# A change to a kernel

A Trainium2 kernel in raw Bass. Each change is traced through the code before it is run; then its result is given, and at the end why.

## The inputs

From the reference program:

~~~python
D_MODEL = 1024
BATCH = 1
SEQ = 256
DEPTH = 2
GRID_W = 64
CTX_LEN = 256
HEAD_DIM = 64
ATTN_SCALE = HEAD_DIM ** -0.5
NA_HEADS = 8
NA_WIDTH = NA_HEADS * HEAD_DIM
WIN_ROWS = 8
WIN_COLS = 16
QCOL_BLK = 16
KCOL_BAND = QCOL_BLK + WIN_COLS
POOL_WINDOWS = (2, 4, 8, 16)
POOL_GROUPS = 4
POOL_GW = 128
POOL_WIDTH = POOL_GROUPS * POOL_GW
SWA_HEADS = 8
SWA_KV_HEADS = 2
SWA_GROUP = SWA_HEADS // SWA_KV_HEADS
SWA_WIDTH = SWA_HEADS * HEAD_DIM
SWA_KV_WIDTH = SWA_KV_HEADS * HEAD_DIM
SWA_WINDOW = 128
SWA_BLK = 128
ROPE_THETA = 10000.0
ROPE_AXIS_DIM = HEAD_DIM // 2
N_BRANCHES = 3
BRANCH_W = 512
IN_DIM = 3 * NA_WIDTH + POOL_WIDTH + SWA_WIDTH + 2 * SWA_KV_WIDTH + N_BRANCHES * D_MODEL
N_GROUPS = 4
EXP_PER_GROUP = 8
N_EXPERTS = N_GROUPS * EXP_PER_GROUP
TOP_K = 2
D_EXPERT = 512
MOE_BLK = 128
N_MOD = 6
NORM_EPS = 1e-6
NEG_INF = -1e30
kernel_name = 'hybrid_natten_pool_swa_hmoe_dit'
_drawn_inputs = setup_inputs
def setup_inputs(seed: int = 0) -> dict:
    key = jax.random.key(seed)
    ks = jax.random.split(key, 23)
    f32 = jnp.float32
    def nrm(k, shape, std):
        return jax.random.normal(k, shape, f32) * std
    D = D_MODEL
    return {
        'x': nrm(ks[0], (BATCH, SEQ, D), 1.0),
        'c': nrm(ks[1], (BATCH, D), 1.0),
        'ctx': nrm(ks[2], (BATCH, CTX_LEN, D), 1.0),
        'c_ctx': nrm(ks[3], (D,), 1.0),
        'w_mod': nrm(ks[4], (DEPTH, D, N_MOD * D), D ** -0.5),
        'b_mod': nrm(ks[5], (DEPTH, N_MOD * D), 0.02),
        'norm1_g': 1.0 + nrm(ks[6], (DEPTH, D), 0.02),
        'norm2_g': 1.0 + nrm(ks[7], (DEPTH, D), 0.02),
        'w_in': nrm(ks[8], (DEPTH, D, IN_DIM), D ** -0.5),
        'rpb_a': nrm(ks[9], (DEPTH, NA_HEADS, 2 * WIN_ROWS - 1, 2 * WIN_COLS - 1), 0.5),
        'w_pool': nrm(ks[10], (DEPTH, POOL_GROUPS, POOL_GW, POOL_GW), POOL_GW ** -0.5),
        'pool_scale': 1.0 + nrm(ks[11], (DEPTH, POOL_WIDTH), 0.1),
        'sink_c': nrm(ks[12], (DEPTH, SWA_HEADS), 1.0),
        'w_branch': nrm(ks[13], (DEPTH, N_BRANCHES, BRANCH_W, D), BRANCH_W ** -0.5),
        'w_out': nrm(ks[14], (DEPTH, D, D), D ** -0.5),
        'w_router_group': nrm(ks[15], (DEPTH, D, N_GROUPS), D ** -0.5),
        'b_router_group': nrm(ks[16], (DEPTH, N_GROUPS), 0.01),
        'w_router_expert': nrm(ks[17], (DEPTH, D, N_EXPERTS), D ** -0.5),
        'b_router_expert': nrm(ks[18], (DEPTH, N_EXPERTS), 0.01),
        'w_exp_gate': nrm(ks[19], (DEPTH, N_EXPERTS, D, D_EXPERT), D ** -0.5),
        'w_exp_up': nrm(ks[20], (DEPTH, N_EXPERTS, D, D_EXPERT), D ** -0.5),
        'w_exp_down': nrm(ks[21], (DEPTH, N_EXPERTS, D_EXPERT, D), D_EXPERT ** -0.5),
        'final_g': 1.0 + nrm(ks[22], (D,), 0.02),
    }
def setup_inputs(seed=0):
    import zlib
    import numpy as np
    out = dict(_drawn_inputs(seed))
    spreads = {}
    factors = {'sink_c': 8.0, 'b_router_expert': 4.341, 'final_g': 8.031, 'b_router_group': 2.904}
    for name, (base, spread) in spreads.items():
        noise = np.random.default_rng([zlib.crc32(name.encode()), seed]).standard_normal(out[name].shape)
        drawn = base * np.exp(spread * noise) if base else spread * noise
        out[name] = jnp.asarray(drawn.astype(out[name].dtype))
    for name, factor in factors.items():
        out[name] = (out[name] * factor).astype(out[name].dtype)
    return out
~~~

## The kernel

This version passes the check below. Parts that the changes do not touch are left out, as marked.

~~~python
from contextlib import ExitStack
import concourse.bass as bass
from concourse import mybir
F32 = mybir.dt.float32
F32R = mybir.dt.float32r
BF16 = mybir.dt.bfloat16
I32 = mybir.dt.int32
U32 = mybir.dt.uint32
ALU = mybir.AluOpType
ACT = mybir.ActivationFunctionType
AX = mybir.AxisListType.X
P = 128
D = 1024
KC = D // P
SEQ = 256
NTOK = 2 * SEQ
DEPTH = 2
HD = 64
SBUF_TOP = 229344
HEADS = 8
ROWS, GW = 4, 64
SCALE = HD ** -0.5
IN_TILES = 5888 // P
COLS = {"aq": 0, "ak": 4, "av": 8, "u": 12, "cq": 16, "ck": 20, "cv": 21, "g": 22}
N_MOD = 6
MB = 384
MOD_BLOCKS, MBC = N_MOD * D // MB, MB // P
FIRST_MODS = -(-2 * D // MB)
WEIGHT_SLOTS = 6
DMA_SCRATCH = 4096
EPS = 1e-6
NEG = -1e30
RPB_REPEATS = GW + 1
NG, EPG = 4, 8
NE = NG * EPG
FE = 512
BLK = 64
HALF = BLK // 2
MORE = 32
AHEAD = 4
PAIRS = NE // 2
AHEAD_PAIRS = 1
LATENT, CONTEXT = slice(0, SEQ), slice(SEQ, NTOK)
CONST_COLS = {"ident": 128, "rot": 128, "mean": 128, "cos": 256, "sin": 256, "colok": 64, "colneg": 64,
# ... lines 45 to 49 left out
NCONST = _at
class Signal:
    def __init__(self, sem, counts):
        self.sem, self.counts, self.n, self.seen = sem, counts, 0, {}
    def tick(self, *step, by=1):
        self.n += by
        self.seen[step] = self.n
        return by
    def at(self, *step):
        return self.counts[step] if self.counts else 1
def mixer_jobs(l):
    both = l == 0
# ... lines 62 to 102 left out
def hybrid_block(nc, t, out, counts=None):
    signals = {}
    y_rows = nc.dram_tensor("y_rows", (3 * NTOK + BLK, D), F32).ap()
    ctx = ExitStack()
    with ctx:
        def sb(name, shape, dt=F32):
            return ctx.enter_context(nc.sbuf_tensor(name, shape, dt))
        def signal(name):
            s = Signal(ctx.enter_context(nc.semaphore(name)), counts and counts[name])
            signals[name] = s
            return s
        def placed(name, shape, at, dt=F32):
            return nc.alloc_sbuf_tensor_at(name, shape, dt, offset=at)
        MOE_AT = SBUF_TOP - 96 * 1024
        ARENA_AT = MOE_AT - 46 * 1024
        HT_AT = ARENA_AT - 4 * KC * NTOK
        WS_AT = HT_AT - WEIGHT_SLOTS * 4 * D
        xt = sb("xt", [P, KC, NTOK])
        ht = placed("ht", [P, KC, NTOK], HT_AT)
        arena = placed("arena", [P, 46 * 256], ARENA_AT)
        moe = placed("moe", [P, 96 * 256], MOE_AT)
        ws = placed("ws", [P, WEIGHT_SLOTS, 8, P], WS_AT)
        aux = sb("aux", [P, 4, 512])
        mrow = sb("mrow", [P, 512])
        ident, rot, mean_w = sb("ident", [P, P]), sb("rot", [P, P]), sb("mean_w", [P, P])
        cos, sin = sb("cos", [P, SEQ]), sb("sin", [P, SEQ])
        colok, colneg = sb("colok", [P, GW]), sb("colneg", [P, GW])
        edge = sb("edge", [P, 4, 16])
        small = sb("small", [P, 32])
        tri_b, ones_b = sb("tri_b", [P, P], BF16), sb("ones_b", [P, P], BF16)
        cond = sb("cond", [P, KC, 32])
        colv = sb("colv", [P, 144])
        modv = sb("modv", [P, DEPTH, 2, N_MOD * KC])
        gain = sb("gain", [P, 2, 2, KC])
        half_gate = sb("half_gate", [P, 2, KC])
        sink, minus_sink = sb("sink", [P, DEPTH, HEADS]), sb("minus_sink", [P, DEPTH, HEADS])
        wr = sb("wr", [P, KC, NG + NE])
        br = sb("br", [P, NG + NE])
        stat = sb("stat", [P, 2, 16])
        eps = sb("eps", [P, 1])
        route_w = sb("route_w", [P, 2, 4])
        dest = sb("dest", [P, 2, 4], U32)
        slots1 = sb("slots1", [P, NTOK])
        n_of = sb("n_of", [1, NE], I32)
        start_of = sb("start_of", [1, NE], I32)
        ps = ctx.enter_context(nc.psum_tensor("ps", [P, 8, 512], F32))
        def part(base, kib, size, *dims, dt=F32):
            v = base[:, int(kib * 256):int((kib + size) * 256)]
            if dt is not F32:
                v = v.bitcast(dt)
            if len(dims) == 2:
                v = v.rearrange("p (a b) -> p a b", b=dims[1])
            if len(dims) == 3:
                v = v.rearrange("p (a b c) -> p a b c", b=dims[1], c=dims[2])
            return v
# ... lines 158 to 172 left out
        xs_o, xg_o = aux[0:MORE, 2:4, :].rearrange("p a b -> p (a b)"), part(arena, 44, 1)
        sq_tile = [part(arena, 32 + 4 * i, 4, KC, P) for i in range(2)]
        yg = [[part(base, at + 8 * i + 4 * k, 4) for k in range(2)] for base, at in ((arena, 16), (moe, 48)) for i in range(2)]
        act_g, act_g_o = aux[:, 0, 0:256], aux[:, 1, 0:P]
# ... lines 177 to 200 left out
        ck_raw, rt0, rt1 = prob[0][:, 0, :], prob[0][:, 1, 0:SEQ], prob[0][:, 1, SEQ:]
        sq, rs = [aux[:, i, :] for i in range(3)], aux[:, 3, :]
        swa = aux[:, 3, :].rearrange("p (q k) -> p q k", q=2)
        aux_flat = aux[:, :, :].rearrange("p a b -> p (a b)")
        pad = [aux_flat[:, i * 544:(i + 1) * 544].rearrange("p (s n) -> p s n", s=2) for i in range(2)]
        bias = [aux[:, i, :].rearrange("p (q r k) -> p q r k", q=2, r=ROWS) for i in range(4)]
        tile_bank, score_bank = [ps[:, i, :] for i in range(2)], ps[:, 2:4, :]
        prob_bank = ps[:, 4:6, :].rearrange("p b (k q) -> p (b k) q", q=SEQ)
        pv_bank, misc = ps[:, 6, :], ps[:, 7, :]
# ... lines 210 to 227 left out
        def gu_slot(e):
            return 2 * e if e < 2 else 1 - e % 2
        def gu_loads(slot, before=NE):
            return sum(gu_slot(e) == slot for e in range(before))
        def mod_place(i):
            return i if i < FIRST_MODS else i % 2
        def width(l):
            return NTOK if l == 0 else SEQ
        def streams(l):
            return [(0, LATENT), (1, CONTEXT)] if l == 0 else [(0, LATENT)]
        def kt_of(kind, h):
            return (ck[HD * (h % 2):HD * (h % 2) + HD, h // 4, :] if kind == "c"
                    else ak[HD * (h % 2):HD * (h % 2) + HD, h // 2, :])
        def q_of(kind):
            return cq if kind == "c" else aq
        def v_of(kind, h, tile):
            return (cv[:, tile, HD * (h // 4):HD * (h // 4) + HD] if kind == "c"
                    else av[:, tile, HD * h:HD * h + HD])
# ... lines 246 to 269 left out
        def plan_banks():
            order = [("in", c) for c in range(KC)]
            for l in range(DEPTH):
                for j in mixer_jobs(l):
                    if j[0] == "tile":
                        order.append((l,) + j[1:])
                    if j[0] == "pool":
                        order += [(l, "pool", gr) for gr in range(4)]
                order += [(l, "g2", n) for n in range(KC)] + [(l, "wo", n) for n in range(KC)]
            return {step: i % 2 for i, step in enumerate(order)}
# ... lines 280 to 289 left out
        def high_part(i):
            return w_first if i in firsts else w_hi[:, i % 2]
        def ws_release(l, job):
            if job[0] == "tile":
                return g["tile_done"], (l, job[1], job[2])
            if job[0] == "pool":
                return g["pool_done"], (l, 3)
            if job[0] == "g2":
                return g["gate_done"], (l, job[1])
            if job[0] == "wb" and job[1] == 0 and l == 0:
                return g["branches_ab"], (l, job[2])
            if job[0] == "wb":
                return g["branch_done"], (l, job[2])
            return g["out_done"], (l, job[1])
        block = ctx.enter_context(nc.Block())
        @block.sync
        def _(sp):
            def const(name, dst):
                a, b = CONST_AT[name]
                sp.dma_start(dst, t["consts"][:, a:b]).then_inc(g["consts_in"].sem, g["consts_in"].tick(name, by=16))
# ... lines 310 to 317 left out
            a, b = CONST_AT["mean"]
            sp.dma_start(mean_w[:, :], t["consts"][:, a:b]).then_inc(g["mean_in"].sem, g["mean_in"].tick(by=16))
            sp.dma_start(vec_rows[0:96, 0, :], t["b_mod"].rearrange("l (a p) -> (l a) p", p=P)) \
                .then_inc(g["vecs_in"].sem, g["vecs_in"].tick(0, by=16))
# ... lines 322 to 329 left out
            def load_mod(l, n):
                i = len(mods)
                mods.append((l, n))
                if i >= FIRST_MODS:
                    last = i - FIRST_MODS if i < FIRST_MODS + 2 else i - 2
                    sp.wait_ge(g["modp_done"].sem, g["modp_done"].at(*mods[last]))
                at = mod_place(i)
                sp.dma_start(mw[at], t["w_mod"][l, n]).then_inc(mw_in[at].sem, mw_in[at].tick(l, n, by=16))
            def load_gate_up(e_src, slot, pieces=range(4)):
                for i in pieces:
                    sp.dma_start(wgu[slot][i], e_src(t["w_exp_gate_up"])[:, 2 * i:2 * i + 2]).then_inc(gu_in[slot].sem, 16)
            def load_down(e_src, slot):
                for i in range(2):
                    sp.dma_start(wd[slot][i], e_src(t["w_exp_down"])[:, 2 * i:2 * i + 2]).then_inc(wd_in[slot].sem, 16)
            held = []
            def load_weight(l, src, m, job):
                slot = len(held) % WEIGHT_SLOTS
                if len(held) >= WEIGHT_SLOTS:
                    last, step = held[-WEIGHT_SLOTS]
                    sp.wait_ge(last.sem, last.at(*step))
                sp.dma_start(ws[:, slot, 0:m, :], src).then_inc(ws_in[slot].sem, ws_in[slot].tick(l, job, by=16))
                held.append(ws_release(l, job))
# ... lines 352 to 361 left out
            for l in range(DEPTH):
# ... lines 363 to 372 left out
                load_gate_up(lambda w: w[l, 2], 1)
                sp.wait_ge(g["hturn_done"].sem, g["hturn_done"].at(l, 2 * (width(l) // P) - 1))
                load_gate_up(lambda w: w[l, 1], 2, (3,))
                def next_gate_up(e, s, freed):
                    for i in range(4):
                        sp.wait_ge(g["gu_used"].sem, 4 * (NE * l + freed) + i + 1)
                        load_gate_up(lambda w: w[l, bass.ds(e, 1)].rearrange("a p k n -> (a p) k n"), 1 - s, (i,))
                def next_down(e, s):
                    sp.wait_ge(g["down_done"].sem, NE * l + e - 1)
                    load_down(lambda w: w[l, bass.ds(e, 1)].rearrange("a p k n -> (a p) k n"), s)
# ... lines 383 to 389 left out
            sp.wait_ge(g["fin_copied"].sem, g["fin_copied"].at(1))
            sp.wait_ge(g["prep"].sem, g["prep"].at("fin", 1))
            sp.dma_start(out[0].rearrange("(t p) d -> p t d", p=P), hr[:, 0:2, :]) \
                .then_inc(g["out_saved"].sem, g["out_saved"].tick(0, by=16))
            sp.wait_ge(g["out_saved"].sem, 16)
        @block.tensor
        def _(pe):
            free = {}
            def claim(bank):
                if bank in free:
                    s, step = free.pop(bank)
                    pe.wait_ge(s.sem, s.at(*step))
            def next_tile_bank(*step):
                claim(tile_banks[step])
                return tile_banks[step]
            def product(l, job, bank, cols, hi, lo, ready=None, rows=range(KC), hi_at=0):
                slot, w = ws_slots[(l, job)], w_hi[:, split_at[(l, job)] % 2]
                pe.wait_ge(g["w_lo_set"].sem, g["w_lo_set"].at(l, job))
                for i, k in enumerate(rows):
                    if ready:
                        pe.wait_ge(g[ready].sem, g[ready].at(l, k))
                    a_hi, a_lo = hi[:, hi_at + i, 0:cols], lo[:, i, 0:cols]
                    pe.matmul(ps[:, bank, 0:cols], w[:, k, :], a_hi, start=(i == 0), stop=False)
                    pe.matmul(ps[:, bank, 0:cols], w[:, k, :], a_lo, start=False, stop=False)
                    mm = pe.matmul(ps[:, bank, 0:cols], w_lo[:, slot, k, :], a_hi, start=False, stop=(k == rows[-1]))
                return mm
# ... lines 416 to 428 left out
            def weights(l, job):
                slot = ws_slots[(l, job)]
                pe.wait_ge(ws_in[slot].sem, ws_in[slot].at(l, job))
                return ws[:, slot]
# ... lines 433 to 451 left out
            def modp(l, n):
                i = n_mod[0]
                n_mod[0] += 1
                bank, at = (2 + i % 2 if i < FIRST_MODS else 7), mod_place(i)
                claim(bank)
                pe.wait_ge(mw_in[at].sem, mw_in[at].at(l, n))
                for k in range(KC):
                    q = k % 4
                    mm = pe.matmul(ps[32 * q:32 * q + 32, bank, 0:MB], cond[:, k, :], mw[at][:, k, :], start=(k < 4), stop=(k >= 4))
                mm.then_inc(g["modp_done"].sem, g["modp_done"].tick(l, n))
                free[bank] = (g["modp_copied"], (l, n))
            def modt(l, n):
                first = l == 0 and n < FIRST_MODS
                bank, rows = (4 + n % 2, mrows[n % 2]) if first else (7, mrow)
                if first:
                    pe.wait_ge(g["modp_copied"].sem, g["modp_copied"].at(l, n))
                claim(bank)
                for q in range(MBC):
                    mm = pe.transpose(ps[:, bank, q * P:(q + 1) * P], rows[:, q * P:(q + 1) * P], ident[:, :])
                mm.then_inc(g["modt_done"].sem, g["modt_done"].tick(l, n))
                free[bank] = (g["mod_summed"], (l, n))
            def mean(l, which, c):
                w = width(l) if which != "n1" else NTOK
                if c == 0:
                    claim(6)
                pe.wait_ge(g["sq_done"].sem, g["sq_done"].at(l, which, c))
                pe.matmul(pv_bank[:, 0:w], mean_w[:, :], sq[c % 3][:, 0:w], start=(c == 0), stop=(c == KC - 1)) \
                    .then_inc(g["mean_done"].sem, g["mean_done"].tick(l, which, c))
                if c == KC - 1:
                    free[6] = (g["rstd_sqrt"], (l, which))
# ... lines 482 to 491 left out
            for l in range(DEPTH):
# ... lines 493 to 631 left out
                for k in range(KC):
                    pe.wait_ge(g["norm_add"].sem, g["norm_add"].at(l, "n2", k))
                    mm = pe.matmul(ps[0:NG + NE, 6, 0:w_all], wr[:, k, :], ht[:, k, 0:w_all], start=(k == 0), stop=(k == KC - 1))
                mm.then_inc(g["logits_t"].sem, g["logits_t"].tick(l))
# ... lines 636 to 659 left out
                def pick_x(half):
                    for tile in range(nt):
                        for rows in (hr_hi, hr_lo):
                            mm = pe.matmul(ps[:, 7 * half, :], pick[:, tile, :], rows[:, tile, 512 * half:512 * half + 512],
                                           start=(tile == 0 and rows is hr_hi), stop=(tile == nt - 1 and rows is hr_lo))
                    if half:
                        mm.then_inc(g["xs_done"].sem, 1)
                def turn_x(half):
                    for c in range(4):
                        at = (4 * half + c) * P
                        mm = pe.transpose(ps[:, 7 * half, c * P:(c + 1) * P], xs[:, at:at + P], ident[:, :])
                    if half:
                        mm.then_inc(g["xt_done"].sem, 1)
                def gate_up(s, w):
                    for k in range(KC):
                        for j in range(2):
                            mm = pe.matmul(ps[BLK * j:BLK * j + BLK, 2, :].rearrange("p (g n) -> p g n", g=2), xg[:, k, BLK * s:BLK * s + BLK],
                                           w[k // 2][:, k % 2, 512 * j:512 * j + 512].rearrange("p (g n) -> p g n", g=2), start=(k == 0), stop=(k == KC - 1))
                            if k % 2 and j:
                                mm.then_inc(g["gu_used"].sem, 1)
                def turn_h(src):
                    for c in range(2):
                        mm = pe.transpose(ps[:, 1, c * P:(c + 1) * P], src[:, c * P:(c + 1) * P], ident[:, :])
                    mm.then_inc(g["hidt_done"].sem, 1)
                def down(bank, src, w, sem):
                    for k in range(4):
                        for j in range(2):
                            mm = pe.matmul(ps[BLK * j:BLK * j + BLK, bank, :], src[:, k % 2, BLK * (k // 2):BLK * (k // 2) + BLK],
                                           w[k // 2][:, k % 2, 512 * j:512 * j + 512], start=(k == 0), stop=(k == 3))
                    mm.then_inc(sem, 1)
# ... lines 690 to 740 left out
                        def more_block(b):
                            more_slots(pe.snap(n_more, min_val=0, max_val=64), slot, landed, s, two)
                            pe.reg_add(n_more, n_more, 1)
# ... lines 744 to 765 left out
                    down(4, hid_t, wd[s], g["down_done"].sem)
                for e in range(2 * AHEAD_PAIRS):
                    expert(e, e // 2, e % 2, gu_slot(e), gu_loads(gu_slot(e), e + 1))
                with pe.Fori(AHEAD_PAIRS, PAIRS) as two:
                    for s in range(2):
                        expert(2 * two + s, two, s, 1 - s, two + s)
                after = (l + 1, "n1") if l + 1 < DEPTH else (l, "fin")
                pe.wait_ge(g["y_copied"].sem, NE * (l + 1) + 1)
                def mean_tile(tile):
                    if tile == 0:
                        claim(6)
                    pe.wait_ge(g["sq_done"].sem, g["sq_done"].at(*after, tile))
                    for c in range(KC):
                        mm = pe.matmul(pv_bank[:, tile * P:(tile + 1) * P], mean_w[:, :], sq_tile[tile % 2][:, c, :],
                                       start=(c == 0), stop=(c == KC - 1))
                    mm.then_inc(g["mean_done"].sem, g["mean_done"].tick(*after, tile))
                for tile in range(nt):
                    banks = 2 + 2 * (tile % 2), 3 + 2 * (tile % 2)
                    for bank in banks:
                        claim(bank)
                    pe.wait_ge(g["comb"].sem, g["comb"].at(l, tile))
                    for c in range(KC):
                        mm = pe.transpose(ps[:, banks[c // 4], (c % 4) * P:(c % 4 + 1) * P], hr[:, tile, c * P:(c + 1) * P], ident[:, :])
                    mm.then_inc(g["comb_turned"].sem, g["comb_turned"].tick(l, tile))
                    for bank in banks:
                        free[bank] = (g["comb_added"], (l, tile))
                    if tile:
                        mean_tile(tile - 1)
                for bank in (2, 3, 4, 5):
                    claim(bank)
                mean_tile(nt - 1)
                free[6] = (g["rstd_sqrt"], after)
            for tile in range(2):
                for half in range(2):
                    for c in range(4):
                        pe.wait_ge(g["fin_scaled"].sem, g["fin_scaled"].at(4 * half + c))
                        mm = pe.transpose(ps[:, 2 + 2 * tile + half, c * P:(c + 1) * P],
                                          ht[:, 4 * half + c, tile * P:(tile + 1) * P], ident[:, :])
                    mm.then_inc(g["fin_turned"].sem, g["fin_turned"].tick(tile, half))
        @block.scalar
        def _(act):
            def chain(ins):
                ins.then_inc(g["achain"].sem, g["achain"].tick())
                act.wait_ge(g["achain"].sem, g["achain"].n)
# ... lines 810 to 814 left out
            def modp_copy(l, n):
                act.wait_ge(g["modp_done"].sem, g["modp_done"].at(l, n))
                if l == 0 and n < FIRST_MODS:
                    if n >= 2:
                        act.wait_ge(g["modt_done"].sem, g["modt_done"].at(l, n - 2))
                    src, dst = ps[:, 2 + n % 2, 0:MB], mrows[n % 2]
                else:
                    prev = (l, n - 1) if n else (l - 1, MOD_BLOCKS - 1)
                    act.wait_ge(g["modt_done"].sem, g["modt_done"].at(*prev))
                    src, dst = misc[:, 0:MB], mrow
                nc.scalar.activation(dst[:, 0:MB], src, ACT.Copy).then_inc(g["modp_copied"].sem, g["modp_copied"].tick(l, n))
            def squares(l, which):
                w = width(l) if which != "n1" else NTOK
                if which == "n1" and l == 0:
                    act.wait_ge(g["in_copied"].sem, g["in_copied"].at(KC - 2))
                    act.wait_ge(g["prep"].sem, g["prep"].at("xt", KC - 1))
                for c in range(KC):
                    if which == "n2":
                        act.wait_ge(g["added"].sem, g["added"].at(l, c))
                        round_weights(l, ("wo", c))
                    if c >= 3:
                        act.wait_ge(g["mean_done"].sem, g["mean_done"].at(l, which, c - 3))
                    nc.scalar.activation(sq[c % 3][:, 0:w], xt[:, c, 0:w], ACT.Square) \
                        .then_inc(g["sq_done"].sem, g["sq_done"].tick(l, which, c))
                root(l, which, KC - 1)
            def root(l, which, last):
                w = width(l) if which != "n1" else NTOK
                act.wait_ge(g["mean_done"].sem, g["mean_done"].at(l, which, last))
                nc.scalar.activation(rs[:, 0:w], pv_bank[:, 0:w], ACT.Sqrt, bias=eps[:, 0:1]) \
                    .then_inc(g["rstd_sqrt"].sem, g["rstd_sqrt"].tick(l, which))
            def round_weights(l, job, ahead=2):
                i = split_at[(l, job)] + ahead
                if i < len(split_order) and split_order[i][0] == l and (l == 0 or split_order[i][1] != ("g2", 1) or job[0] == "g2"):
                    round_item(i)
            def round_item(i):
                item = split_order[i]
                slot = ws_slots[item]
                act.wait_ge(ws_in[slot].sem, ws_in[slot].at(*item))
                if i >= 2 and i - 2 not in firsts:
                    last, step = ws_release(*split_order[i - 2])
                    act.wait_ge(last.sem, last.at(*step))
                m = 4 if item[1][:2] == ("wb", 8) else KC
                nc.scalar.activation(high_part(i)[:, 0:m], ws[:, slot, 0:m, :], ACT.Copy) \
                    .then_inc(g["w_hi_set"].sem, g["w_hi_set"].tick(*item))
            def round_first(l):
                for kind in ("ck", "cv"):
                    round_item(split_at[(l, ("tile", kind, 0))])
            def shift(l, which, first):
                for c in range(KC):
                    act.wait_ge(g["norm_mul"].sem, g["norm_mul"].at(l, which, c))
                    both = streams(0) if which == "n1" else streams(l)
                    for s, cols in both:
                        ins = nc.scalar.activation(ht[:, c, cols], ht[:, c, cols], ACT.Identity,
                                                   bias=modv[:, l, s, first + c:first + c + 1])
                    ins.then_inc(g["norm_add"].sem, g["norm_add"].tick(l, which, c))
                    if which == "n1":
                        act.wait_ge(g["norm_add"].sem, g["norm_add"].at(l, which, c))
                        nc.scalar.activation(ht_hi[:, c, :], ht[:, c, :], ACT.Copy) \
                            .then_inc(g["h_hi"].sem, g["h_hi"].tick(l, c))
            for l in range(DEPTH):
                w_all = width(l)
                if l == 0:
                    act.wait_ge(g["vec_ready"].sem, g["vec_ready"].at("eps"))
                if l == 0:
                    squares(l, "n1")
                if l == 0:
                    for n in range(FIRST_MODS):
                        if n == 4:
                            round_first(0)
                        modp_copy(0, n)
                shift(l, "n1", 0)
                round_item(split_at[(l, ("tile", "cq", 0))])
                for j in mixer_jobs(l):
# ... lines 888 to 966 left out
                def round_merged(n):
                    act.wait_ge(g["merged"].sem, g["merged"].at(l, n))
                    nc.scalar.activation(mt_hi[:, n, 0:w_all], mt[:, n, 0:w_all], ACT.Copy) \
                        .then_inc(g["mt_hi_set"].sem, g["mt_hi_set"].tick(l, n))
# ... lines 971 to 1004 left out
                def save_rows(src, row, signal, first=0, rows=BLK):
                    for j in range(2):
                        at = BLK * j + first
                        act.dma_start(y_rows[bass.ds(row, rows), j * 512:(j + 1) * 512], src[at:at + rows, :]) \
                            .then_inc(signal.sem, 16)
                act.wait_ge(g["dest_set"].sem, g["dest_set"].at(l, 2))
                def save_more(row):
                    for j in range(4):
                        act.dma_start(y_rows[bass.ds(row, MORE), 256 * j:256 * j + 256], ysb_o[MORE * j:MORE * j + MORE, :]) \
                            .then_inc(g["yo_saved"].sem, 16)
# ... lines 1015 to 1030 left out
                        def more_block(b):
                            more = act.snap(n_more, min_val=0, max_val=64)
                            act.wait_ge(g["guo_done"].sem, more + 1)
                            nc.scalar.activation(act_g_o, ps[:, 6, 0:P], ACT.Silu).then_inc(g["siluo_done"].sem, 1)
                            act.wait_ge(g["downo_done"].sem, more + 1)
                            act.wait_ge(g["yo_saved"].sem, more * 64 + 64)
                            nc.scalar.activation(ysb_o, ps[:, 6, 0:256], ACT.Copy).then_inc(g["yo_copied"].sem, 1)
                            act.wait_ge(g["yo_copied"].sem, more + 2)
                            save_more(act.snap(row + b * MORE, min_val=0, max_val=2 * NTOK))
                            act.reg_add(n_more, n_more, 1)
# ... lines 1041 to 1060 left out
                    act.nop()
                with act.Fori(0, PAIRS) as two:
                    for s in range(2):
                        expert(2 * two + s)
                act.wait_ge(g["y_saved"].sem, 32 * NE * (l + 1) + 32)
                act.wait_ge(g["yt_saved"].sem, act.snap(n_tails, min_val=0, max_val=64) * 32 + 32)
                act.wait_ge(g["yo_saved"].sem, act.snap(n_more, min_val=0, max_val=64) * 64 + 64)
                act.sem_inc(g["prep"].sem, g["prep"].tick("y", l))
                after = (l + 1, "n1") if l + 1 < DEPTH else (l, "fin")
                def square_tile(tile):
                    act.wait_ge(g["comb_added"].sem, g["comb_added"].at(l, tile))
                    if tile >= 2:
                        act.wait_ge(g["mean_done"].sem, g["mean_done"].at(*after, tile - 2))
                    nc.scalar.activation(sq_tile[tile % 2], xt[:, :, tile * P:(tile + 1) * P], ACT.Square) \
                        .then_inc(g["sq_done"].sem, g["sq_done"].tick(*after, tile))
                act.wait_ge(g["dest_set"].sem, g["dest_set"].at(l, 2))
                for tile in range(nt):
                    got = yg_got[tile]
                    act.wait_ge(got.sem, got.at(l, tile, 1))
                    nc.scalar.activation(hr[:, tile, :], yg[tile][0], ACT.Copy, scale=route_w[:, 0, tile:tile + 1]) \
                        .then_inc(g["comb_half"].sem, g["comb_half"].tick(l, tile))
                    if tile:
                        square_tile(tile - 1)
                if l + 1 < DEPTH:
                    round_first(l + 1)
                square_tile(nt - 1)
                root(*after, nt - 1)
            for tile in range(2):
                act.wait_ge(g["fin_turned"].sem, g["fin_turned"].at(tile, 1))
                nc.scalar.activation(hr[:, tile, 512:1024], ps[:, 3 + 2 * tile, :], ACT.Copy) \
                    .then_inc(g["prep"].sem, g["prep"].tick("fin", tile))
        @block.vector
        def _(dve):
            v = nc.vector
            def chain(ins):
                ins.then_inc(g["dchain"].sem, g["dchain"].tick())
                dve.wait_ge(g["dchain"].sem, g["dchain"].n)
            v.memset(eps[:, :], EPS).then_inc(g["vec_ready"].sem, g["vec_ready"].tick("eps"))
            chain(v.memset(cond[:, :, :], 0.0))
            chain(v.memset(ones_b[:, :], 1.0))
# ... lines 1101 to 1110 left out
            def mod_sum(l, n):
                dve.wait_ge(g["modt_done"].sem, g["modt_done"].at(l, n))
                cols = slice(MBC * n, MBC * n + MBC)
                src = ps[:, 4 + n % 2 if l == 0 and n < FIRST_MODS else 7, 0:MB]
                v.tensor_reduce(modv[:, l, :, cols], src.rearrange("p (q j r) -> p r q j", q=MBC, j=4)[:, 0:2], AX, ALU.add) \
                    .then_inc(g["mod_summed"].sem, g["mod_summed"].tick(l, n))
                dve.wait_ge(g["mod_summed"].sem, g["mod_summed"].at(l, n))
                bm = colv[:, 48 * l + MBC * n:48 * l + MBC * n + MBC].unsqueeze(1).broadcast_to([P, 2, MBC])
                v.tensor_tensor(modv[:, l, :, cols], modv[:, l, :, cols], bm, ALU.add) \
                    .then_inc(g["mod_ready"].sem, g["mod_ready"].tick(l, n))
            def leave_weights(l, job, ahead=2):
                i = split_at[(l, job)] + ahead
                if i < len(split_order) and split_order[i][0] == l and (l == 0 or split_order[i][1] != ("g2", 1) or job[0] == "g2"):
                    leave_item(i)
            def leave_item(i):
                item = split_order[i]
                dve.wait_ge(g["w_hi_set"].sem, g["w_hi_set"].at(*item))
                m = 4 if item[1][:2] == ("wb", 8) else KC
                v.tensor_tensor(w_lo[:, ws_slots[item], 0:m], ws[:, ws_slots[item], 0:m, :], high_part(i)[:, 0:m].bitcast(F32),
                                ALU.subtract).then_inc(g["w_lo_set"].sem, g["w_lo_set"].tick(*item))
            def gains(l, norm):
                dve.wait_ge(g["mod_ready"].sem, g["mod_ready"].at(l, (MOD_BLOCKS if l or norm else FIRST_MODS) - 1))
                first = KC * (1 + 3 * norm)
                for s in range(2):
                    ins = v.scalar_tensor_tensor(gain[:, norm, s, :], modv[:, l, s, first:first + KC], 1.0,
                                                 colv[:, 96 + 16 * norm + KC * l:96 + 16 * norm + KC * (l + 1)], ALU.add, ALU.mult)
                if norm:
                    chain(v.tensor_scalar(half_gate[:, :, :], modv[:, l, :, 2 * KC:3 * KC], 0.5, None, ALU.mult))
                else:
                    chain(ins)
            def reciprocal_rms(l, which):
                w = width(l) if which != "n1" else NTOK
                dve.wait_ge(g["rstd_sqrt"].sem, g["rstd_sqrt"].at(l, which))
                v.reciprocal(rs[:, 0:w], rs[:, 0:w]).then_inc(g["rstd_done"].sem, g["rstd_done"].tick(l, which))
                dve.wait_ge(g["rstd_done"].sem, g["rstd_done"].at(l, which))
            def leave_h(l, c):
                dve.wait_ge(g["h_hi"].sem, g["h_hi"].at(l, c))
                v.tensor_tensor(ht_lo[:, c, :], ht[:, c, :], ht_hi[:, c, :].bitcast(F32), ALU.subtract) \
                    .then_inc(g["h_lo"].sem, g["h_lo"].tick(l, c))
            def scale_norm(l, which):
                w = width(l) if which != "n1" else NTOK
                for c in range(KC):
                    if which == "fin":
                        v.scalar_tensor_tensor(ht[:, c, 0:w], xt[:, c, 0:w], colv[:, 128 + c:129 + c], rs[:, 0:w], ALU.mult, ALU.mult) \
                            .then_inc(g["fin_scaled"].sem, g["fin_scaled"].tick(c))
                        continue
                    for s, cols in (streams(0) if which == "n1" else streams(l)):
                        ins = v.scalar_tensor_tensor(ht[:, c, cols], xt[:, c, cols], gain[:, int(which == "n2"), s, c:c + 1],
                                                     rs[:, cols], ALU.mult, ALU.mult)
                    ins.then_inc(g["norm_mul"].sem, g["norm_mul"].tick(l, which, c))
                    if which == "n1" and c >= 2:
                        leave_h(l, c - 2)
                if which == "n1":
                    leave_h(l, KC - 2)
                    leave_h(l, KC - 1)
            def leave_first(l):
                for kind in ("ck", "cv"):
                    leave_item(split_at[(l, ("tile", kind, 0))])
            reciprocal_rms(0, "n1")
            for n in range(FIRST_MODS):
                if n == 4:
                    leave_first(0)
                mod_sum(0, n)
            for l in range(DEPTH):
                w_all = width(l)
                gains(l, 0)
                if l:
                    gains(l, 1)
                    leave_first(l)
                    reciprocal_rms(l, "n1")
                scale_norm(l, "n1")
                leave_item(split_at[(l, ("tile", "cq", 0))])
                if l == 0:
                    dve.wait_ge(g["consts_in"].sem, g["consts_in"].at("tri"))
                    chain(v.tensor_copy(tri_b[:, :], arena[:, 0:P]))
                last_tr = {}
                for j in mixer_jobs(l):
                    if j[0] == "tile" and j[1] != "ck":
                        leave_weights(l, j)
                    elif j[0] == "rope":
# ... lines 1191 to 1197 left out
                        else:
                            for kv in range(2):
                                rows = slice(HD * kv, HD * kv + HD)
                                for half in range(2):
                                    to = slice(HD * half, HD * half + HD)
                                    v.tensor_copy(ck[to, kv, CONTEXT], ck_raw[rows, CONTEXT])
                                    ins = v.tensor_tensor(ck[to, kv, LATENT], rt0[rows], rt1[rows], ALU.add)
                        ins.then_inc(g["rope_out"].sem, g["rope_out"].tick(l, kind, c))
                        dve.wait_ge(g["rope_out"].sem, g["rope_out"].at(l, kind, c))
                    elif j[0] == "qk":
# ... lines 1208 to 1218 left out
                        if s == "x":
                            for hh in range(2):
                                add = swa[:, h % 2, :] if kind == "c" else bias[h % 4][:, hh].rearrange("p r k -> p (r k)")
                                v.tensor_tensor_reduce(pb[:, hh, 0:SEQ], score_bank[:, hh, 0:SEQ], add, 1.0, NEG, ALU.add, ALU.max,
                                                       st[:, 8 + hh:9 + hh])
# ... lines 1224 to 1238 left out
                        if kind == "c":
                            chain(v.tensor_tensor(st[:, 12:14], total, st[:, 6:8], ALU.add))
                            total = st[:, 12:14]
                        chain(v.reciprocal(st[:, 14:16], total))
                        n = NTOK if s == "x" else SEQ
                        for qt in range(2):
# ... lines 1245 to 1263 left out
                def leave_merged(n):
                    dve.wait_ge(g["mt_hi_set"].sem, g["mt_hi_set"].at(l, n))
                    v.tensor_tensor(mt_lo[:, n, 0:w_all], mt[:, n, 0:w_all], mt_hi[:, n, 0:w_all].bitcast(F32), ALU.subtract) \
                        .then_inc(g["mt_lo_set"].sem, g["mt_lo_set"].tick(l, n))
# ... lines 1268 to 1302 left out
                def tmp(at, *dims):
                    a = r[:, at:at + dims[0] * (dims[1] if len(dims) > 1 else 1)]
                    return a.rearrange("p (a b) -> p a b", b=dims[1]) if len(dims) > 1 else a
                def spread(a, m):
                    return a.unsqueeze(2).broadcast_to([P, nt, m])
# ... lines 1308 to 1326 left out
                def top_one_hot(values, best, score, order, top, out, m):
                    chain(v.tensor_reduce(best, values, AX, ALU.max))
                    chain(v.tensor_tensor(score, values, spread(best, m), ALU.is_ge))
                    chain(v.tensor_tensor(score, score, order.unsqueeze(1).broadcast_to([P, nt, m]), ALU.mult))
                    chain(v.tensor_reduce(top, score, AX, ALU.max))
                    chain(v.tensor_tensor(out, score, spread(top, m), ALU.is_equal))
# ... lines 1333 to 1362 left out
                def set_pair(e):
                    out = pick[:, 0:nt, :].rearrange("p t (j n) -> p t j n", j=2)
                    v.tensor_tensor(out, place1[:, 0:nt, bass.ds(e, 2)].unsqueeze(3).broadcast_to([P, nt, 2, BLK]),
                                    slots1[:, 0:BLK].unsqueeze(1).unsqueeze(1).broadcast_to([P, nt, 2, BLK]), ALU.is_equal) \
                        .then_inc(g["pick_set"].sem, 1)
                def set_pick_o(e, first):
                    v.tensor_tensor(pick_o[:, 0:nt, :], place1[:, 0:nt, bass.ds(e, 1)].broadcast_to([P, nt, MORE]),
                                    slots1[:, bass.ds(first, MORE)].unsqueeze(1).broadcast_to([P, nt, MORE]), ALU.is_equal) \
                        .then_inc(g["picko_set"].sem, 1)
                def copy_xs():
                    v.tensor_copy(xs[:, 0:512], ps[:, 0, :])
                    v.tensor_copy(xs[:, 512:1024], ps[:, 7, :]).then_inc(g["xs_copied"].sem, 1)
                def copy_xg():
                    v.tensor_copy(xg[:, 0:4, :], ps[:, 0, :].rearrange("p (k n) -> p k n", n=P))
                    v.tensor_copy(xg[:, 4:8, :], ps[:, 7, :].rearrange("p (k n) -> p k n", n=P)).then_inc(g["xt_copied"].sem, 1)
# ... lines 1378 to 1394 left out
                chain(v.tensor_scalar(w_sum, gap, 1.0, None, ALU.add))
                chain(v.reciprocal(w_sum, w_sum))
                chain(v.tensor_tensor(route_w[:, 0, 0:nt], p_grp, w_sum, ALU.mult))
                v.tensor_tensor(route_w[:, 1, 0:nt], route_w[:, 0, 0:nt], gap, ALU.mult) \
# ... lines 1399 to 1442 left out
                def add_tile(tile):
                    cols, s = slice(tile * P, (tile + 1) * P), tile // 2
                    dve.wait_ge(g["comb_turned"].sem, g["comb_turned"].at(l, tile))
                    for c in range(KC):
                        ins = v.scalar_tensor_tensor(xt[:, c, cols], ps[:, 2 + 2 * (tile % 2) + c // 4, (c % 4) * P:(c % 4 + 1) * P],
                                                     modv[:, l, s, 5 * KC + c:5 * KC + c + 1], xt[:, c, cols], ALU.mult, ALU.add)
                    ins.then_inc(g["comb_added"].sem, g["comb_added"].tick(l, tile))
                for tile in range(nt):
                    dve.wait_ge(g["comb_half"].sem, g["comb_half"].at(l, tile))
                    v.scalar_tensor_tensor(hr[:, tile, :], yg[tile][1], route_w[:, 1, tile:tile + 1], hr[:, tile, :], ALU.mult, ALU.add) \
                        .then_inc(g["comb"].sem, g["comb"].tick(l, tile))
                    if tile:
                        add_tile(tile - 1)
                add_tile(nt - 1)
                dve.wait_ge(g["comb_added"].sem, g["comb_added"].at(l, nt - 1))
            reciprocal_rms(DEPTH - 1, "fin")
            scale_norm(DEPTH - 1, "fin")
            for tile in range(2):
                dve.wait_ge(g["fin_turned"].sem, g["fin_turned"].at(tile, 0))
                v.tensor_copy(hr[:, tile, 0:512], ps[:, 2 + 2 * tile, :]).then_inc(g["fin_copied"].sem, g["fin_copied"].tick(tile))
        @block.gpsimd
        def _(pool):
            q = nc.gpsimd
            def chain(ins):
                ins.then_inc(g["pchain"].sem, g["pchain"].tick())
                pool.wait_ge(g["pchain"].sem, g["pchain"].n)
            for l in range(DEPTH):
                w_all = width(l)
                nt = w_all // P
                if l:
                    pool.wait_ge(g["routed"].sem, g["routed"].at(l - 1))
                for i, (dst, src) in enumerate((
# ... lines 1475 to 1478 left out
                    pool.dma_start(dst, src).then_inc(g["router_in"].sem, g["router_in"].tick(l, i, by=16))
                pool.wait_ge(g["norm_mul"].sem, g["norm_mul"].at(l, "n1", KC - 1))
                a, b = CONST_AT["swa"]
                pool.dma_start(aux[:, 3, :], t["consts"][:, a:b]).then_inc(g["swa_in"].sem, g["swa_in"].tick(l, by=16))
# ... lines 1483 to 1505 left out
                def load_bias(h):
                    if h >= 4:
                        pool.wait_ge(g["max_done"].sem, g["max_done"].at(l, "a", "x", h - 4))
                    elif h == 3:
                        pool.wait_ge(g["max_done"].sem, g["max_done"].at(l, "c", "x", HEADS - 1))
                    for hh in range(2):
                        for j in range(2):
                            row = 7 - (2 * (h % 2) + j)
                            at = ((l * HEADS + 2 * (h // 2) + hh) * 15 + row) * RPB_REPEATS * 31 + 15
                            src = bass.AP(rpb.tensor, at, [[30, GW], [RPB_REPEATS * 31, ROWS], [1, GW]])
                            pool.dma_start(bias[h % 4][GW * j:GW * j + GW, hh], src) \
                                .then_inc(bias_in[h % 4].sem, bias_in[h % 4].tick(l, h, hh, j, by=16))
                load_bias(0)
# ... lines 1519 to 1537 left out
    def put(name, a):
        lo, hi = CONST_AT[name]
        a = np.asarray(a, np.float32).reshape(P, -1)
        c[:, lo:lo + a.shape[1]] = a
# ... lines 1542 to 1576 left out
_INS = ["x", "c", "ctx", "c_ctx", "w_mod", "b_mod", "norm1_g", "norm2_g", "w_in", "rpb_a", "w_pool", "pool_scale",
# ... lines 1578 to 1593 left out
def kernel(**inputs):
# ... lines 1595 to 1599 left out
    arrays["in_rpb_a_dram"] = _np.tile(inputs["rpb_a"], (1, 1, 1, RPB_REPEATS))
    arrays["in_consts_dram"] = constants()
    def build(counts):
        nc = _bacc.Bacc("TRN2", target_bir_lowering=False, num_devices=1, dynamic_dma_scratch_size=DMA_SCRATCH)
        t = {n[3:-5]: nc.dram_tensor(n, a.shape, _mybir.dt.from_np(a.dtype), kind="ExternalInput").ap() for n, a in arrays.items()}
        out = nc.dram_tensor("out_0_dram", (1, SEQ, D), F32, kind="ExternalOutput").ap()
        return nc, hybrid_block(nc, t, out, counts)
# ... lines 1607 to 1611 left out
~~~

## The check

Each version is built for the chip and then run in the instruction-level simulator with its race detector on. The run must end, and the outputs must be finite and agree with the reference within bounds. A version can fail by a data race, a semaphore race, a deadlock, NaN or inf, wrong values, a read of memory that it has not written, or a refusal by the build. The simulator fills memory that was never written with NaN and refuses most reads of bytes that still belong to an earlier tile.

## Change 1, to the kernel above

~~~diff
--- before.py
+++ after.py
@@ -140,6 +140,7 @@
         br = sb("br", [P, NG + NE])
         stat = sb("stat", [P, 2, 16])
         eps = sb("eps", [P, 1])
+        root_one = sb("root_one", [P, 1])
         route_w = sb("route_w", [P, 2, 4])
         dest = sb("dest", [P, 2, 4], U32)
         slots1 = sb("slots1", [P, NTOK])
@@ -794,7 +795,7 @@
                 for bank in (2, 3, 4, 5):
                     claim(bank)
                 mean_tile(nt - 1)
-                free[6] = (g["rstd_sqrt"], after)
+                free[6] = (g["rstd_sqrt"], after + (nt - 1,))
             for tile in range(2):
                 for half in range(2):
                     for c in range(4):
@@ -828,6 +829,8 @@
                 if which == "n1" and l == 0:
                     act.wait_ge(g["in_copied"].sem, g["in_copied"].at(KC - 2))
                     act.wait_ge(g["prep"].sem, g["prep"].at("xt", KC - 1))
+                if which == "n2":
+                    load_roots()
                 for c in range(KC):
                     if which == "n2":
                         act.wait_ge(g["added"].sem, g["added"].at(l, c))
@@ -836,12 +839,13 @@
                         act.wait_ge(g["mean_done"].sem, g["mean_done"].at(l, which, c - 3))
                     nc.scalar.activation(sq[c % 3][:, 0:w], xt[:, c, 0:w], ACT.Square) \
                         .then_inc(g["sq_done"].sem, g["sq_done"].tick(l, which, c))
-                root(l, which, KC - 1)
-            def root(l, which, last):
-                w = width(l) if which != "n1" else NTOK
+                root(l, which, KC - 1, slice(0, w))
+            def root(l, which, last, cols, *tile):
                 act.wait_ge(g["mean_done"].sem, g["mean_done"].at(l, which, last))
-                nc.scalar.activation(rs[:, 0:w], pv_bank[:, 0:w], ACT.Sqrt, bias=eps[:, 0:1]) \
-                    .then_inc(g["rstd_sqrt"].sem, g["rstd_sqrt"].tick(l, which))
+                nc.scalar.activation(rs[:, cols], pv_bank[:, cols], ACT.Sqrt, bias=eps[:, 0:1]) \
+                    .then_inc(g["rstd_sqrt"].sem, g["rstd_sqrt"].tick(l, which, *tile))
+            def load_roots():
+                nc.scalar.activation(root_one[:, :], eps[:, :], ACT.Sqrt)
             def round_weights(l, job, ahead=2):
                 i = split_at[(l, job)] + ahead
                 if i < len(split_order) and split_order[i][0] == l and (l == 0 or split_order[i][1] != ("g2", 1) or job[0] == "g2"):
@@ -1067,12 +1071,15 @@
                 act.wait_ge(g["yo_saved"].sem, act.snap(n_more, min_val=0, max_val=64) * 64 + 64)
                 act.sem_inc(g["prep"].sem, g["prep"].tick("y", l))
                 after = (l + 1, "n1") if l + 1 < DEPTH else (l, "fin")
+                def root_tile(tile):
+                    root(*after, tile, slice(tile * P, (tile + 1) * P), tile)
                 def square_tile(tile):
                     act.wait_ge(g["comb_added"].sem, g["comb_added"].at(l, tile))
                     if tile >= 2:
                         act.wait_ge(g["mean_done"].sem, g["mean_done"].at(*after, tile - 2))
                     nc.scalar.activation(sq_tile[tile % 2], xt[:, :, tile * P:(tile + 1) * P], ACT.Square) \
                         .then_inc(g["sq_done"].sem, g["sq_done"].tick(*after, tile))
+                load_roots()
                 act.wait_ge(g["dest_set"].sem, g["dest_set"].at(l, 2))
                 for tile in range(nt):
                     got = yg_got[tile]
@@ -1081,10 +1088,13 @@
                         .then_inc(g["comb_half"].sem, g["comb_half"].tick(l, tile))
                     if tile:
                         square_tile(tile - 1)
+                    if tile >= 2:
+                        root_tile(tile - 2)
                 if l + 1 < DEPTH:
                     round_first(l + 1)
                 square_tile(nt - 1)
-                root(*after, nt - 1)
+                root_tile(nt - 2)
+                root_tile(nt - 1)
             for tile in range(2):
                 act.wait_ge(g["fin_turned"].sem, g["fin_turned"].at(tile, 1))
                 nc.scalar.activation(hr[:, tile, 512:1024], ps[:, 3 + 2 * tile, :], ACT.Copy) \
@@ -1143,6 +1153,12 @@
                 dve.wait_ge(g["rstd_sqrt"].sem, g["rstd_sqrt"].at(l, which))
                 v.reciprocal(rs[:, 0:w], rs[:, 0:w]).then_inc(g["rstd_done"].sem, g["rstd_done"].tick(l, which))
                 dve.wait_ge(g["rstd_done"].sem, g["rstd_done"].at(l, which))
+            def reciprocal_tile(l, which, tile):
+                cols = slice(tile * P, (tile + 1) * P)
+                dve.wait_ge(g["rstd_sqrt"].sem, g["rstd_sqrt"].at(l, which, tile))
+                v.reciprocal(rs[:, cols], rs[:, cols]).then_inc(g["rstd_done"].sem, g["rstd_done"].tick(l, which, tile))
+                if tile == (4 if which == "n1" else 2) - 1:
+                    dve.wait_ge(g["rstd_done"].sem, g["rstd_done"].at(l, which, tile))
             def leave_h(l, c):
                 dve.wait_ge(g["h_hi"].sem, g["h_hi"].at(l, c))
                 v.tensor_tensor(ht_lo[:, c, :], ht[:, c, :], ht_hi[:, c, :].bitcast(F32), ALU.subtract) \
@@ -1177,7 +1193,8 @@
                 if l:
                     gains(l, 1)
                     leave_first(l)
-                    reciprocal_rms(l, "n1")
+                    for tile in range(2, 4):
+                        reciprocal_tile(l, "n1", tile)
                 scale_norm(l, "n1")
                 leave_item(split_at[(l, ("tile", "cq", 0))])
                 if l == 0:
@@ -1453,9 +1470,12 @@
                         .then_inc(g["comb"].sem, g["comb"].tick(l, tile))
                     if tile:
                         add_tile(tile - 1)
+                    if tile >= 2:
+                        reciprocal_tile(l + 1, "n1", tile - 2)
                 add_tile(nt - 1)
                 dve.wait_ge(g["comb_added"].sem, g["comb_added"].at(l, nt - 1))
-            reciprocal_rms(DEPTH - 1, "fin")
+            for tile in range(2):
+                reciprocal_tile(DEPTH - 1, "fin", tile)
             scale_norm(DEPTH - 1, "fin")
             for tile in range(2):
                 dve.wait_ge(g["fin_turned"].sem, g["fin_turned"].at(tile, 0))
~~~

### Trace

1. The hunks, in the diff's order.
 - `root_one`, [P,1] fp32, a new SBUF tensor.
 - PE: `free[6]` now names `rstd_sqrt` at `after + (nt - 1,)`.
 - ACT `squares`: `load_roots()` when `which == "n2"`.
 - ACT `root`: gains `cols` and an optional tile in its step; reads `pv_bank` (bank 6), writes `rs` (`aux[:, 3, :]`).
 - ACT combine: `load_roots()` in front, `root_tile(tile - 2)` inside the loop, two roots after it.
 - DVE: `reciprocal_tile`; tiles 0 and 1 in layer 0's combine loop, 2 and 3 at layer 1's start, both "fin" tiles at the end.

2. Space. `WS_AT` = 229344 − 98304 − 47104 − 16384 − 24576 = 42976. The printed `sb` tensors add up to:
 - xt 16384, aux 8192, mrow 2048, three [P,P] 1536, cos and sin 2048, col masks 512: 30720.
 - edge 256, small 128, bf16 pair 512, cond 1024, colv 576, modv 768: 33984.
 - gain 128, half_gate 64, sinks 128, wr 1152, br 144, stat 128, eps 4, route_w 32, dest 32, slots1 2048, n_of and start_of 256: 38100.
 With 4096 of DMA scratch that is 42196. The new 4 bytes, or 32 if padded, leave several hundred. It fits, unless an omitted line allocates more.

3. `load_roots` reads `eps` and writes `root_one`. Is `eps` written first? DVE does `v.memset(eps[:, :], EPS)` with `vec_ready`, and ACT waits `vec_ready` at "eps" in layer 0, before both uses. Nothing reads `root_one`; its rewrites are all on ACT, and between two of them ACT waits for `norm_mul`, which DVE signals only after it has waited for an `rstd_sqrt` that ACT issued after the earlier rewrite. [P,1] fp32 SBUF operands are legal for an activation. Closed.

4. Semaphore steps. `rstd_sqrt` ticks (0,"n1"), (0,"n2"), then (1,"n1",0..3), (1,"n2"), ("1","fin",0..1) in ACT order, so values 1, 2, 3 to 6, 7, 8 and 9. DVE asks for (l + 1,"n1",tile − 2) with l = 0: values 3 and 4, then 5 and 6. At l = 1, nt = 2 and `tile >= 2` never holds, so no step (2,"n1",..) is requested. "fin" asks for 8 and 9. The PE claim of bank 6 in layer 1 asks for (1,"n1",3) = 6, the last root. `rstd_done` ticks the same way: (0,"n1") 1, (0,"n2") 2, tiles 3 to 6, and the wait at tile 3 needs 6, which all four reciprocals must supply. For "fin", tile 1 is the last, and `2 - 1` selects it. The names agree.

5. Deadlock, layer 0, nt = 4.
 - Trip 2: ACT emits `comb_half` 2, squares tile 1 after `comb_added` 1, then awaits `mean_done` 0. PE produced that mean in its trip 1 from `sq_done` 0. DVE in its trip 2 emits `comb` 2, adds tile 1, then awaits root 0. Every awaited event lies earlier.
 - Trip 3: ACT emits `comb_half` 3, squares tile 2, awaits `mean_done` 1, which PE issues in trip 2 after tile 2's transposes. DVE adds tile 2 before it awaits root 1, so ACT's `comb_added` 2 arrives.
 - Tail: DVE adds tile 3, PE, which means tile 2 in trip 3, means tile 3, ACT roots 2 and 3.
 - Layer 1, nt = 2: squares 0 and 1, roots 0 and 1, no cycle.

6. Writes to `rs`. Are the columns still in use by another holder when root 0 writes them earlier than before? `xs_o` shares `aux[:, 2:4]` in the experts; ACT has already waited `y_saved`, `yt_saved` and `yo_saved` to their totals, which end the expert stores. The next `swa` DMA into `aux[:, 3, :]` waits `norm_mul` (l,"n1",KC−1), after the reciprocals are consumed. Each reciprocal touches only the 128 columns of its own root. Closed.

7. Bank 6. PE's `mean_tile` writes `pv_bank[:, tile * P:(tile + 1) * P]`, and ACT's root reads `pv_bank[:, cols]`. All four tiles' columns are bytes 0 to 2047 of the single bank 6, all partitions. Formerly the only root followed `mean_done` of the last tile, so no matmul was outstanding on the bank. Now, does anything hold PE off bank 6 during root 0?
 - PE, `mean_tile(1)`: the claim runs only under `if tile == 0:`. Its waits are `sq_done` (after, 1), plus the transposes' waits before it: `comb` 2 and the bank claims of 2 and 3.
 - ACT, trip 2: `square_tile(1)` increments `sq_done` 1, and the next instruction is `root_tile(0)`, waiting only `mean_done` 0.
 So the completion of square 1 releases both: PE writes columns 128:256 with eight matmuls while ACT reads columns 0:128. No semaphore runs from root 0 to `mean_tile(1)`.

8. Could later trips or data disjointness save it? In trip 3, `square_tile(2)` releases `mean_tile(2)`, and `root_tile(1)` reads columns 128:256 beside it. At the tail, `root_tile(2)` meets `mean_tile(3)`. In layer 1, `square_tile(1)` releases `mean_tile(1)`, then `root_tile(0)` follows at once. The columns are disjoint, and the `start` of tile 1 clears written-bits, not data, so tile 0's sums would survive as bytes. But the Trainium skill's PSUM page says that two engines on one bank and 32-partition quadrant collide even at disjoint columns, an error with wrong reads. Ordering by address therefore does not close this; a wait would be needed and none is printed.

9. Reciprocal neighbours on DVE: `reciprocal_tile(0)` works on SBUF only and waits its root; `scale_norm` follows the final `rstd_done` wait. No further fault there.

10. Weighing. Names, counts, space and liveness hold. What remains is the PSUM conflict on bank 6 between ACT's early roots and PE's next mean, unordered in layer 0 and again in layer 1; both sides are released by the same `sq_done`, so real overlap is likely. It is first met at root 0 against `mean_tile(1)` in layer 0. The forecast is a bank conflict reported as a data race, with the residual doubt that disjoint columns might go unreported.

Verdict before the run: it fails with a data race (chance of passing: 17 in 100).

### Result

The version failed with a data race.

~~~text
PsumBankConflict: PSUM bank conflict (core 0): PE WRITE(ps) and the earlier Activation READ(ps) both use PSUM bank 6, partitions 0-31, and nothing orders them: the earlier instruction is Activation instruction #603 and engine PE is only synchronized with Activation instructions through #602.
Prior Instruction I-9227 : ACT Activation wait:S[mean_done]>=17 out=[dt.float32@aux_set+1536:[[2048, 128], [1, 128]]] in=[dt.float32@ps_set+3072:[[4096, 128], [1, 128]], dt.float32@eps_set:[[1, 128], [1, 1]], 1, 0] func=ActivationFunctionType.Sqrt  update:S[rstd_sqrt]++1
Current Instruction I-4833 :  PE Matmult wait:S[sq_done]>=18 out=[dt.float32@ps_set+3200:[[4096, 128], [1, 128]]] in=[dt.float32@arena_50_set+9216:[[11776, 128], [1, 128]], dt.float32@mean_w_set:[[128, 128], [1, 128]]] start_tensor_calc=True stop_tensor_calc=False tile_size=(128, 128) tile_position=(0, 0) 
~~~

## Trying a fix

Step 7 found it. PE's Matmult at `sq_done` 18, offset 3200, is `mean_tile(1)`; Activation's Sqrt at `mean_done` 17, offset 3072, is `root_tile(0)`, both in bank 6. Each later mean must wait for the previous tile's `rstd_sqrt`; one `else` in `mean_tile` covers both layers.

~~~diff
--- before.py
+++ after.py
@@ -776,4 +776,6 @@
                     if tile == 0:
                         claim(6)
+                    else:
+                        pe.wait_ge(g["rstd_sqrt"].sem, g["rstd_sqrt"].at(*after, tile - 1))
                     pe.wait_ge(g["sq_done"].sem, g["sq_done"].at(*after, tile))
                     for c in range(KC):
~~~

Each root now ends before PE writes the next mean into bank 6. ACT issues `root_tile(t - 1)` directly after `square_tile(t)`, and that root needs only `mean_done` t - 1, so no cycle forms in the loop or tail. The requested counts are 3 to 5 in layer 0 and 8 in layer 1, all ticked. No memory is added. A second fault hidden behind the first, likely in omitted uses of `aux`, is the main remaining risk. Chance of passing: 90 in 100.

The patched version passed the check.

The run confirms that `mean_tile(1)` ordered behind `root_tile(0)` removes the reported conflict, and finds no second fault; the patched version was not run on a chip. The patch cures the fault and keeps the per-tile roots, giving up the overlap of each root with the next tile's mean. "Each later mean must wait" is too narrow: means and roots that alternate between two free banks would also do. The feared conflict in left-out uses of `aux` was a guess and did not appear.

## Why change 1 failed

The deciding rule is in the Trainium skill's PSUM page: order two engines by bank and 32-partition quadrant, even at disjoint columns. In the earlier kernel the single root waited for the last tile's `mean_done`, so no mean was left to run beside it. The fault is real on a chip too: when the two overlap, it raises `PSUM_COLLISION`, status 1004, and colliding reads mostly return wrong data.

The trace in hindsight. The forecast was right, and step 7 decided it. Its words "the completion of square 1 releases both" are false, as are step 10's "both sides are released by the same `sq_done`": the root's only wait is for `mean_done`; it merely follows the square on ACT's queue, while PE waits for `sq_done`. The missing order is unaffected. The sums 42976 and 42196 and the `rstd_sqrt` values 1 to 9 recount correctly, but step 4 misnames the last two steps: `(l, "fin")` gives the integer 1, not the string "1". The result settles step 10's doubt about disjoint columns. The failing run stopped before it reported the later pairs in step 8; the patched version orders them with the same wait. Step 8's "a wait would be needed" is too narrow, since a separate bank would part the two as well. Step 6 on `xs_o` partly rests on left-out expert lines.

To carry over. When one late PSUM read is split into early per-tile reads, check that the next tile's matmul is ordered against the previous read, or uses another bank or other 32-partition quadrants; disjoint columns of one bank and quadrant do not suffice.
